# A change to a kernel

A Trainium2 kernel in raw Bass. Each change is traced through the code before it is run; then its result is given, and at the end why.

## The inputs

From the reference program:

~~~python
D_MODEL = 1024
BATCH = 1
SEQ = 256
DEPTH = 2
N_MEM = 256
EPS = 1e-6
ROPE_THETA = 10000.0
ATT_HEADS = 8
ATT_KV_HEADS = 2
ATT_HEAD_DIM = D_MODEL // ATT_HEADS
IDX_HEADS = 4
IDX_DIM = 64
TOPK_MAX = 256
Q_BLOCK = 128
GDN_HEADS = 8
GDN_DK = 128
GDN_DV = 128
CONV_K = 4
CHUNK = 64
XATT_HEADS = 4
XATT_HEAD_DIM = D_MODEL // XATT_HEADS
FF_DIM = -(-8 * D_MODEL // (3 * 256)) * 256
A_Q = ATT_HEADS * ATT_HEAD_DIM
A_KV = ATT_KV_HEADS * ATT_HEAD_DIM
I_Q = IDX_HEADS * IDX_DIM
I_K = IDX_DIM
I_W = IDX_HEADS
B_QK = GDN_HEADS * GDN_DK
B_V = GDN_HEADS * GDN_DV
B_QKV = 2 * B_QK + B_V
B_A = GDN_HEADS
B_B = GDN_HEADS
G_A = A_Q
G_B = B_V
IN_SPLITS = (A_Q, A_KV, A_KV, I_Q, I_K, I_W, B_QKV, B_A, B_B, G_A, G_B)
IN_COLS = A_Q + 2 * A_KV + I_Q + I_K + I_W + B_QKV + B_A + B_B + G_A + G_B
kernel_name = "hybrid_dsa_gdn_parallel_block"
_drawn_inputs = setup_inputs
def setup_inputs(seed: int = 0) -> dict:
    key = jax.random.key(seed)
    ks = jax.random.split(key, 24)
    f32 = jnp.float32
    def dense(k, shape, fan_in):
        return jax.random.normal(k, shape, f32) * (fan_in ** -0.5)
    def gain(k):
        return 1.0 + 0.02 * jax.random.normal(k, (DEPTH, D_MODEL), f32)
    x = jax.random.normal(ks[0], (BATCH, SEQ, D_MODEL), f32)
    mem = jax.random.normal(ks[1], (BATCH, N_MEM, D_MODEL), f32)
    offsets = jax.random.randint(ks[2], (BATCH, 1), 0, 1024, dtype=jnp.int32)
    positions = offsets + jnp.arange(SEQ, dtype=jnp.int32)[None, :]
    dt = jnp.exp(jax.random.uniform(ks[6], (DEPTH, GDN_HEADS), f32,
                                    jnp.log(0.001), jnp.log(0.1)))
    return {
        "x": x,
        "mem": mem,
        "positions": positions,
        "norm_mix_pre": gain(ks[3]),
        "w_in": dense(ks[4], (DEPTH, D_MODEL, IN_COLS), D_MODEL),
        "conv_w": 0.5 * jax.random.normal(ks[5], (DEPTH, CONV_K, B_QKV), f32),
        "a_log": jnp.log(jax.random.uniform(ks[7], (DEPTH, GDN_HEADS), f32, 1.0, 16.0)),
        "dt_bias": dt + jnp.log(-jnp.expm1(-dt)),
        "gdn_norm": 1.0 + 0.02 * jax.random.normal(ks[8], (DEPTH, GDN_DV), f32),
        "w_out": dense(ks[9], (DEPTH, A_Q, D_MODEL), A_Q),
        "norm_mix_post": gain(ks[10]),
        "norm_x_pre": gain(ks[11]),
        "norm_mem": gain(ks[12]),
        "w_xq": dense(ks[13], (DEPTH, D_MODEL, D_MODEL), D_MODEL),
        "w_xkv": dense(ks[14], (DEPTH, D_MODEL, 2 * D_MODEL), D_MODEL),
        "w_xo": dense(ks[15], (DEPTH, D_MODEL, D_MODEL), D_MODEL),
        "norm_x_post": gain(ks[16]),
        "norm_ffn_pre": gain(ks[17]),
        "w_gu": dense(ks[18], (DEPTH, D_MODEL, 2 * FF_DIM), D_MODEL),
        "w_down": dense(ks[19], (DEPTH, FF_DIM, D_MODEL), FF_DIM),
        "norm_ffn_post": gain(ks[20]),
    }
def setup_inputs(seed=0):
    import zlib
    import numpy as np
    out = dict(_drawn_inputs(seed))
    spreads = {}
    factors = {'norm_x_pre': 3.009, 'norm_x_post': 2.948, 'norm_ffn_post': 3.622}
    for name, (base, spread) in spreads.items():
        noise = np.random.default_rng([zlib.crc32(name.encode()), seed]).standard_normal(out[name].shape)
        drawn = base * np.exp(spread * noise) if base else spread * noise
        out[name] = __import__('jax').numpy.asarray(drawn.astype(out[name].dtype))
    for name, factor in factors.items():
        out[name] = (out[name] * factor).astype(out[name].dtype)
    return out
~~~

## The kernel

This version passes the check below. Parts that the changes do not touch are left out, as marked.

~~~python
from contextlib import ExitStack
import numpy as np
import concourse.bass as bass
from concourse import mybir
ALU = mybir.AluOpType
ACT = mybir.ActivationFunctionType
AX_X = mybir.AxisListType.X
F32 = mybir.dt.float32
F32R = mybir.dt.float32r
BF16 = mybir.dt.bfloat16
I32 = mybir.dt.int32
P = 128
D = 1024
KT = D // P
S = 256
# ... lines 16 to 32 left out
COL = dict(zip(SIZES, np.cumsum([0] + list(SIZES.values())[:-1]).tolist()))
HALF = KT * P
FF_SLOTS = FF // 256
TOKENWISE = IDX_HEADS + 2 * G_HEADS
both = lambda part, *which: [(part, i, b) for i in which for b in range(2)]
# ... lines 38 to 49 left out
TOTAL = DEPTH * HALVES
HALF_AT = {key: n for n, key in enumerate(STREAM)}
BLOCK = 32
BLOCKS = P // BLOCK
MATS = TILES * G_HEADS
SOLVERS = MATS * BLOCKS
C_IDENT = 0
# ... lines 57 to 64 stand in the diff
TWO_PI_1 = 6.28125
TWO_PI_2 = 2029.0 / 2 ** 20
TWO_PI_3 = 2 * PI - TWO_PI_1 - TWO_PI_2
PI_BELOW = 3.1415925
TABLE_STEPS = 14
WARM_START = 16
WARM_NORM = (12, 2)
# ... lines 72 to 77 left out
        self.after = {}
        self.layer = 0
class Steps:
    def __init__(self, plan, sem, name):
        self.plan, self.sem, self.name, self.count = plan, sem, name, 0
    def mark(self, what):
        self.count += 1
        self.plan.marks[self.name, self.plan.layer, what] = self.count
        return 1
    def at(self, layer, what):
        return self.sem, self.plan.marks.get((self.name, layer, what), 1)
def program(nc, plan, x_in, mem_in, pos_in, weights, params, pre_gains, post_gains, consts, consts_b, m_dram, t_dram, out):
    with ExitStack() as ctx:
# ... lines 91 to 112 left out
        const_t = sb("const", N_CONST)
# ... lines 114 to 140 left out
        psum = ctx.enter_context(nc.psum_tensor("psum", [P, 8, 512], F32))
# ... lines 142 to 147 left out
        y_parts = feat(y_high_t), feat(y_low_t)
        ox = feat(ox_high_t), feat(ox_low_t)
        ff = tuple(ff_t[:, n:n + 3 * 512].rearrange("p (r k t) -> p r k t", r=3, k=2) for n in (0, 3 * 512))
        vx = vx_t[:, :].rearrange("p (c d) -> p c d", c=TILES)
        rope = rope_t[:, :].rearrange("p (w t) -> p w t", w=4)
        ident = const_t[:, C_IDENT:C_IDENT + P]
        after = const_t[:, C_AFTER:C_AFTER + P]
# ... lines 155 to 161 stand in the diff
        decay_bias = constb_t[:, P:5 * P]
        gates = gates_t[:, :].rearrange("p (k t) -> p k t", t=S)
        conv = conv_t[:, :].rearrange("p (k t) -> p k t", t=S)
        th = th_t[:, :].rearrange("p (b n) -> p b n", b=2)
        sq = sq_t[:, :].rearrange("p (b n) -> p b n", b=2)
        grp = lambda t: t[:, 0:2048].rearrange("p (g h n) -> p g h n", g=4, h=4)
        decay, attn, m_up = grp(decay_t), grp(attn_t), grp(m_t)
# ... lines 169 to 176 left out
        t_up = grp(ra_t)
        q = gates_t[:, 0:2048].rearrange("p (h t) -> p h t", h=HEADS)
        pt0 = rb_t[:, :].rearrange("p (h t) -> p h t", h=HEADS)
        t_low = grp(rb_t)
        p0 = y_t[:, 0:1024].rearrange("p (h s) -> p h s", h=HEADS)
        pt1 = rc_t[:, :].rearrange("p (h t) -> p h t", h=HEADS)
        prod = rc_t[:, :].rearrange("p (g h n) -> p g h n", g=4, h=4)
        g_after = vx_t[:, :].rearrange("p (c h n) -> p c h n", c=TILES, h=G_HEADS)
        rhs = grp(vx_t)
        m_block = vx_t[0:SOLVERS, 1024:2048].rearrange("p (j i) -> p j i", j=BLOCK)
        t_block = sq_t[0:SOLVERS, :].rearrange("p (j i) -> p j i", j=BLOCK)
        t_block_low = sq_t[SOLVERS:2 * SOLVERS, :].rearrange("p (i j) -> p i j", i=BLOCK)
        t_psum = psum[0:SOLVERS, 5:7, :].rearrange("p b (j i) -> p (b j) i", i=BLOCK)
        t_diagonal = psum[0:SOLVERS, 5:7, :].rearrange("p b n -> p (b n)")[:, 0::BLOCK + 1]
# ... lines 191 to 209 left out
        ss2a, more = tiny(2), tiny(2)
# ... lines 211 to 213 left out
        two = lambda: tiny(16).rearrange("p (c h) -> p c h", c=TILES)
# ... lines 215 to 243 left out
        pe_gdn = steps("pe_gdn")
# ... lines 245 to 251 left out
        act_gdn = steps("act_gdn")
# ... lines 253 to 259 left out
        dve_gdn = steps("dve_gdn")
# ... lines 261 to 270 left out
        def bank(what):
            return psum[:, plan.banks.get((plan.layer, what), 0), :]
        angles = y_t[:, 2 * S:6 * S].rearrange("p (w t) -> p w t", w=4)
        def tap(k, block):
            col = R_CONV + 24 * k + block
            return param_t[:, col:col + 1]
        def mem_turned(k):
            return psum[:, 4 + k // 2, (k % 2) * S:(k % 2 + 1) * S]
        def junk(c):
            return (sq_t, th_t)[c][:, :]
        def y_tile(c):
            return psum[:, 4 + 2 * c:6 + 2 * c, :].rearrange("p b n -> p (b n)")
        def cols(ap, n):
            m = ap.shape[-1]
# ... lines 285 to 292 stand in the diff
                if n >= HIGHS:
                    act.wait_ge(slots.sem, n - HIGHS + 1)
                nc.scalar.activation(high[:, n % HIGHS, :], raw[:, n % RAWS, :], ACT.Copy).then_inc(high_ready, 1)
                done[0] = n + 1
        def lows(eng, done, upto, mine):
            for n in range(done[0], min(upto, TOTAL)):
                k = n % RAWS
                if mine(n):
                    eng.wait_ge(high_ready, n + 1)
                    eng.tensor_tensor(low[:, k, :], raw[:, k, :], high[:, n % HIGHS, :].bitcast(F32), ALU.subtract).then_inc(low_ready[k], 1)
# ... lines 303 to 310 left out
        def blocks_of(t, b):
            return t[b * BLOCK:(b + 1) * BLOCK, :].rearrange("p (m n) -> p m n", m=MATS)[:, :, b * BLOCK:(b + 1) * BLOCK]
        def blocks_in(dram, b):
            return bass.AP(dram.tensor, b * MATS * BLOCK * BLOCK, [[BLOCK, BLOCK], [BLOCK * BLOCK, MATS], [1, BLOCK]])
        def ahead(what, extra):
            return plan.after.get((plan.layer, what), 0) + extra
        block = ctx.enter_context(nc.Block())
        @block.sync
        def _(sp):
# ... lines 320 to 326 left out
            sp.dma_start(const_t[:, N_FIRST:], consts[:, N_FIRST:]).then_inc(masks_loaded, 16)
# ... lines 328 to 331 left out
            for c in range(TILES):
                for half in range(2):
                    part = slice(512 * half, 512 * half + 512)
# ... lines 335 to 338 left out
        def _(pe):
# ... lines 340 to 343 left out
            for c in range(TILES):
                pe.wait_ge(mem_dve, c + 1)
                for k in range(KT):
                    tr = pe.transpose(mem_turned(k)[:, c * P:(c + 1) * P], mem_block(kx_t)[:, c, k * P:(k + 1) * P], ident)
                    if c == 1 and k % 2 == 1:
                        tr.then_inc(mem_pe, 1)
            for layer in range(DEPTH):
# ... lines 351 to 354 left out
                def mark(done, what):
                    plan.after[layer, what] = used[0]
                    return done.mark(what)
                def claim(what, reader, banks=range(7)):
                    b = min(banks, key=lambda b: ((b - turn[0]) % 8))
                    turn[0] = (b + 1) % 8
                    if b in last:
                        pe.wait_ge(*last[b][0].at(layer, last[b][1]))
                    last[b] = reader
                    plan.banks[layer, what] = b
                    return psum[:, b, :]
# ... lines 366 to 384 left out
                def wide(key, act, reader, banks=range(7), waits={}):
                    o = claim(key, reader, banks)
                    for b in range(2):
                        mm = wide_half(o[:, b * S:(b + 1) * S], HALF_AT[key + (b,)], act, {} if b else waits)
                        mm.then_inc(slots.sem, mark(slots, key if b else (key, "first")))
# ... lines 390 to 392 left out
                def tall(part, i, act, outs, halves=range(2)):
                    for b in halves:
# ... lines 395 to 402 left out
                        mm.then_inc(slots.sem, mark(slots, (part, i) if b else ((part, i), "first")))
                def tall_end(part, i, act, outs):
                    w = []
                    for c in range(TILES):
                        for b in range(2):
# ... lines 408 to 413 left out
                            if c == 1:
                                mm.then_inc(slots.sem, mark(slots, (part, i) if b else ((part, i), "first")))
# ... lines 416 to 421 left out
                def norm_transposes(which):
                    for c in range(TILES):
                        if which == "ffn":
                            keep_busy(WARM_NORM[c], 1)
                        for half in range(2):
# ... lines 427 to 431 left out
                            for k in range(4):
                                b = 4 * half + k
                                tr = pe.transpose(o[:, k * P:(k + 1) * P], xn[:, c, b * P:(b + 1) * P], ident)
                            tr.then_inc(pe_t.sem, mark(pe_t, what))
# ... lines 436 to 446 left out
                for c in range(TILES):
                    tr = pe.transpose(o[:, c * TOKENWISE:(c + 1) * TOKENWISE], small_feat[:, c * P:(c + 1) * P], ident[0:TOKENWISE, 0:TOKENWISE])
                tr.then_inc(pe_t.sem, mark(pe_t, "small_tok"))
                o = claim(("v", 0), (act_copy, "v"))
                for b in range(2):
# ... lines 452 to 458 left out
                    mm.then_inc(slots.sem, mark(slots, ("v", 0) if b else ("v", "first")))
# ... lines 460 to 480 left out
                def gram(kind, g, other, banks):
# ... lines 482 to 488 left out
                    mm.then_inc(pe_gdn.sem, mark(pe_gdn, what))
                pe.wait_ge(masks_loaded, 32)
                for c in range(TILES):
                    pe.wait_ge(*dve_gate.at(layer, ("g_after", c)))
                    for hh in range(2):
# ... lines 494 to 499 left out
                        mm.then_inc(pe_gdn.sem, mark(pe_gdn, what))
                pe.matmul(misc[:, 32:40], after, g_tok[:, 0, :], start=True, stop=True)
                pe.matmul(misc[:, 40:48], upto, g_tok[:, 1, :], start=True, stop=True)\
                    .then_inc(pe_gdn.sem, mark(pe_gdn, "g_sums"))
                def squares(j):
# ... lines 505 to 511 left out
                    mm.then_inc(pe_gdn.sem, mark(pe_gdn, ("squares", j)))
# ... lines 513 to 528 left out
                pe.wait_ge(*act_gdn.at(layer, "e_cum"))
# ... lines 530 to 532 left out
                def softmax_transposes():
                    for j in range(HEADS // 2):
                        what = ("pt0", j)
                        o = claim(what, (act_att, what), (j,))
                        pe.wait_ge(*act_att.at(layer, ("p", 0, j // 2)))
                        pe.wait_ge(*act_att.at(layer, ("p", 1, j)))
                        for i in range(2):
                            pe.transpose(o[:, i * S:i * S + P], p0[:, 2 * j + i, :], ident)
                            tr = pe.transpose(o[:, i * S + P:(i + 1) * S], p1[:, 2 * j + i, 0:P], ident)
                        tr.then_inc(pe_att.sem, mark(pe_att, what))
                    for j in range(HEADS // 4):
                        what = ("pt1", j)
                        o = claim(what, (act_att, what), (j,))
                        for i in range(4):
                            tr = pe.transpose(o[:, i * P:(i + 1) * P], p1[:, 4 * j + i, P:S], ident)
                        tr.then_inc(pe_att.sem, mark(pe_att, what))
# ... lines 549 to 557 left out
                hold("t_block", (5, 6), (act_gdn, "t_block"))
# ... lines 559 to 563 left out
                def attended():
                    pe.wait_ge(*act_att.at(layer, ("pt1", 1)))
                    pe.wait_ge(*act_copy.at(layer, "v"))
                    for j in range(HEADS // 2):
                        what = ("att", j)
                        grp_kv = 2 * j // (HEADS // KV_HEADS)
                        o = claim(what, (dve_att, what), beside)
# ... lines 571 to 576 left out
                for g in range(4):
# ... lines 578 to 582 left out
                    o = claim(what, (dve_gdn, what), beside)
                    if g == 0:
                        pe.wait_ge(*dve_conv.at(layer, ("silu", 11)))
                    for i in range(4):
                        tr = pe.transpose(o[:, i * P:(i + 1) * P], conv[:, 16 + 4 * hh + i, c * P:(c + 1) * P], ident)
                    tr.then_inc(pe_gdn.sem, mark(pe_gdn, what))
                for hh in range(2):
                    what = ("k_tok", hh)
                    o = claim(what, (dve_gdn, what), beside)
                    for i in range(4):
# ... lines 593 to 630 stand in the diff
                for g in range(4):
                    what = ("t_up", 64, g)
                    o = claim(what, (act_gdn, what))
                    pe.wait_ge(*dve_gdn.at(layer, ("t_low", 64, g)))
                    for i in range(4):
                        tr = pe.transpose(o[0:64, i * 64:(i + 1) * 64], t_low[64:P, g, i, 0:64], ident[64:P, 64:P])
                    tr.then_inc(pe_gdn.sem, mark(pe_gdn, what))
                def solve(g):
                    what = ("solved", g)
                    o = claim(what, (dve_gdn, ("v_new", g)), range(4))
                    pe.wait_ge(*act_gdn.at(layer, ("t_up", 64, g)))
                    pe.wait_ge(*dve_gdn.at(layer, ("v_tok" if g < 2 else "rhs", g)))
                    for i in range(4):
                        mm = pe.matmul(o[:, i * P:(i + 1) * P], t_up[:, g, i, :], rhs[:, g, i, :], start=True, stop=True)
                    mm.then_inc(pe_gdn.sem, mark(pe_gdn, what))
                def read_out(g):
                    what = ("o", g)
                    o = claim(what, (dve_gdn, ("o_norm", g)), (4 + g,))
                    for i in range(4):
                        mm = pe.matmul(o[:, i * P:(i + 1) * P], attn[:, g, i, :], v_new[:, g, i, :], start=True, stop=True)
                    mm.then_inc(pe_gdn.sem, mark(pe_gdn, what))
                for g in range(2):
                    solve(g)
                for g in range(2):
                    what = ("state", g)
                    o = claim(what, (act_gdn, what), range(4))
# ... lines 657 to 660 left out
                    mm.then_inc(pe_gdn.sem, mark(pe_gdn, what))
                for g in range(2):
                    what = ("ks", g)
                    o = claim(what, (dve_gdn, what), range(4))
                    pe.wait_ge(*act_gdn.at(layer, ("state", g)))
# ... lines 666 to 668 left out
                    mm.then_inc(pe_gdn.sem, mark(pe_gdn, what))
                for g in range(2):
                    read_out(g)
                for g in range(2):
                    what = ("qs", g)
                    o = claim(what, (dve_gdn, what), range(4))
# ... lines 675 to 677 left out
                    mm.then_inc(pe_gdn.sem, mark(pe_gdn, what))
# ... lines 679 to 686 left out
                for j in range(G_HEADS // 2):
                    what = ("yb", j)
                    o = claim(what, (dve_part, ("y_low", j)), ((4, 6, 5, 7)[j],))
# ... lines 690 to 692 left out
                    for i in range(2):
                        hd = 2 * j + i
                        for c in range(TILES):
                            tr = pe.transpose(o[:, i * S + c * P:i * S + (c + 1) * P], o_tok[:, 2 * c + hd // 4, hd % 4, :], ident)
                    tr.then_inc(pe_gdn.sem, mark(pe_gdn, what))
# ... lines 698 to 728 left out
                def cross_transposes(hd):
# ... lines 730 to 732 left out
                    for b in range(2):
                        for c in range(TILES):
                            tr = pe.transpose(o[:, b * S + c * P:b * S + (c + 1) * P], px[:, c, hd, b * P:(b + 1) * P], ident)
                    tr.then_inc(pe_x.sem, mark(pe_x, what))
# ... lines 737 to 775 left out
                def down(i):
                    pe.wait_ge(*dve_part.at(layer, ("ff_low", i)))
                    for k in range(2):
# ... lines 779 to 783 left out
                        mm.then_inc(slots.sem, mark(slots, ("down", i) if k else (("down", i), "first")))
                def down_end(i):
                    pe.wait_ge(*dve_part.at(layer, ("ff_low", i)))
                    w = []
                    for c in range(TILES):
                        for half in range(2):
                            for k in range(2):
# ... lines 791 to 794 left out
                                if c == 1 and half == 1:
                                    mm.then_inc(slots.sem, mark(slots, ("down", i) if k else (("down", i), "first")))
                            if (c, half) != (1, 1):
                                mm.then_inc(pe_out.sem, mark(pe_out, ("down", c, half)))
                def first_gate():
# ... lines 800 to 810 left out
                    mm.then_inc(slots.sem, mark(slots, (("gate", 0), "first")))
# ... lines 812 to 824 left out
        def _(act):
            act.dma_start(const_t[:, 0:N_FIRST], consts[:, 0:N_FIRST]).then_inc(consts_loaded, 16)
# ... lines 827 to 846 left out
            for layer in range(DEPTH):
# ... lines 848 to 910 left out
                def copy(out, src, producer, what, done, name, **kw):
                    high_parts(ahead(what, 3))
                    act.wait_ge(*producer.at(layer, what))
                    nc.scalar.activation(out, src, ACT.Copy, **kw).then_inc(done.sem, done.mark(name))
# ... lines 915 to 918 left out
                if layer == 0:
                    for j in range(4):
                        act.wait_ge(mem_low_ready, 2 * j + 2)
                        nc.scalar.activation(flat(mem_feat[:, 2 * j:2 * j + 2, :]), psum[:, 4 + j, :], ACT.Copy).then_inc(mem_act, 1)
# ... lines 923 to 937 left out
                nc.scalar.activation(beta, small[:, :, 12:20], ACT.Tanh, scale=0.5).then_inc(act_gdn.sem, act_gdn.mark("beta"))
                nc.scalar.activation(a_exp, param_t[:, R_ALOG:R_ALOG + 8], ACT.Exp).then_inc(act_gdn.sem, act_gdn.mark("a"))
                act.wait_ge(*dve_gate.at(layer, "abs"))
                nc.scalar.activation(ga_e, ga_abs, ACT.Exp, scale=-1.0).then_inc(act_gdn.sem, act_gdn.mark("e"))
                act.wait_ge(*dve_gate.at(layer, "w"))
                nc.scalar.activation(ga_ln, ga_w, ACT.Ln).then_inc(act_gdn.sem, act_gdn.mark("ln"))
# ... lines 944 to 955 left out
                for c in range(TILES):
                    for hh in range(2):
                        what = ("decay", c, hh)
                        high_parts(ahead(what, 3))
                        act.wait_ge(*pe_gdn.at(layer, what))
                        nc.scalar.activation(flat(decay[:, 2 * c + hh, :, :]), bank(what), ACT.Exp).then_inc(act_gdn.sem, act_gdn.mark(what))
                act.wait_ge(*pe_gdn.at(layer, "g_sums"))
                nc.scalar.activation(e_last, psum[:, 7, 32:40], ACT.Exp).then_inc(act_gdn.sem, act_gdn.mark("e_last"))
                nc.scalar.activation(e_cum, psum[:, 7, 40:48], ACT.Exp).then_inc(act_gdn.sem, act_gdn.mark("e_cum"))
# ... lines 965 to 977 left out
                def conv_square(j):
                    act.wait_ge(*dve_conv.at(layer, ("silu", j)))
                    if j >= 2:
                        act.wait_ge(*pe_gdn.at(layer, ("squares", j - 2)))
# ... lines 982 to 1023 left out
                for j in range(HEADS // 2):
                    copy(flat(pt0[:, 2 * j:2 * j + 2, :]), bank(("pt0", j)), pe_att, ("pt0", j), act_att, ("pt0", j))
                high_parts(ahead(("bv", 2), 3))
                for j in range(HEADS // 4):
                    copy(flat(pt1[:, 4 * j:4 * j + 4, :]), bank(("pt1", j)), pe_att, ("pt1", j), act_att, ("pt1", j))
                for b in range(BLOCKS):
# ... lines 1030 to 1032 left out
                act.wait_ge(m_stored, 16 * BLOCKS * (layer + 1))
                act.wait_ge(*pe_gdn.at(layer, ("decay", 1, 1)))
                act.dma_start(vx_t[0:SOLVERS, 1024:2048], m_dram).then_inc(m_gathered, 16)
                def gate(part, i, block0):
                    high_parts(ahead((part, i), 3))
                    act.wait_ge(*slots.at(layer, (part, i)))
                    nc.scalar.activation(flat(gates[:, block0 + 2 * i:block0 + 2 * i + 2, :]), bank((part, i)), ACT.Tanh, scale=0.5)\
# ... lines 1040 to 1042 left out
                for i in range(4):
                    gate("gb", i, 8)
                    if i == 0:
                        act.wait_ge(*dve_gdn.at(layer, "t_block"))
                        nc.scalar.activation(t_block_low, t_psum.rearrange("p j i -> p i j"), ACT.Copy).then_inc(act_gdn.sem, act_gdn.mark("t_block_low"))
                        high_parts(ahead(("gb", 1), 1))
                        act.wait_ge(*act_gdn.at(layer, "t_block_low"))
                        act.dma_start(t_dram[SOLVERS:2 * SOLVERS, :], sq_t[SOLVERS:2 * SOLVERS, :]).then_inc(low_stored, 16)
                        nc.scalar.activation(t_block, t_psum, ACT.Copy).then_inc(act_gdn.sem, act_gdn.mark("t_block"))
                        act.wait_ge(*act_gdn.at(layer, "t_block"))
                        act.dma_start(t_dram[0:SOLVERS, :], sq_t[0:SOLVERS, :]).then_inc(up_stored, 16)
                    if i == 1:
                        act.wait_ge(low_stored, 16 * (layer + 1))
                        act.wait_ge(zeros_ready, 2 * (layer + 1))
                        for b in range(BLOCKS):
                            act.dma_start(blocks_of(rb_t, b), blocks_in(t_dram, BLOCKS + b)).then_inc(low_loaded, 16)
                    if i == 2:
# ... lines 1060 to 1067 stand in the diff
                         pe_gdn, ("t_up", 64, g), act_gdn, ("t_up", 64, g))
                mem_highs(1)
                load_gain(0)
                for g in range(2):
                    copy(flat(state[:, 4 * g:4 * g + 4, :]), bank(("state", g)), pe_gdn, ("state", g), act_gdn, ("state", g))
                for g in range(4):
                    high_parts(ahead(("o", g), 3))
# ... lines 1075 to 1077 left out
                    else:
                        act.wait_ge(*pe_gdn.at(layer, ("o", g)))
                        act.wait_ge(*dve_gdn.at(layer, ("rhs", 2 + g)))
                    nc.scalar.activation(th[:, g % 2, :], bank(("o", g)), ACT.Square).then_inc(act_gdn.sem, act_gdn.mark(("o_sq", g)))
                keys_half_out(1)
                keys_out(3)
                for j in range(G_HEADS // 2):
                    act.wait_ge(*dve_gdn.at(layer, ("y", j)))
                    nc.scalar.activation(flat(y_parts[0][:, 2 * j:2 * j + 2, :]), bank(("yb", j)), ACT.Copy)\
# ... lines 1087 to 1092 left out
                def cross_query(hd):
                    copy(flat(qx[:, 2 * hd:2 * hd + 2, :]), bank(("xq", hd)), slots, ("xq", hd), act_copy, ("xq", hd), scale=-X_DH ** -0.5)
# ... lines 1095 to 1101 left out
                def cross_transposed(hd):
                    copy(pxt[:, :, hd, :], bank(("xpt", hd)).rearrange("p (b t) -> p b t", b=TILES), pe_x, ("xpt", hd), act_att, ("xpt", hd))
                def cross_out(hd):
                    copy(flat(ox[0][:, 2 * hd:2 * hd + 2, :]), bank(("ox", hd)), pe_x, ("ox", hd), act_att, ("ox", hd))
# ... lines 1106 to 1219 left out
        def _(dve):
# ... lines 1221 to 1269 left out
            for layer in range(DEPTH):
# ... lines 1271 to 1274 left out
                def prenorm(which, row, between=None):
                    dve.wait_ge(pre_loaded, 16 * (3 * layer + row + 1))
# ... lines 1277 to 1284 left out
                    for c in range(TILES):
                        for half in range(2):
# ... lines 1287 to 1290 left out
                            V.tensor_tensor(h[1][:, to[0], to[1]], bank(what).rearrange("p (k t) -> p k t", k=4),
                                            h[0][:, to[0], to[1]].bitcast(F32), ALU.subtract).then_inc(dve_part.sem, dve_part.mark(("h_low", which, c, half)))
                def postnorm(part, product, row, final=False):
# ... lines 1294 to 1298 left out
                    if product != "down":
                        low_parts(ahead((product, 1), 2))
                        dve.wait_ge(gain_loaded, 16 * (3 * layer + row + 1))
# ... lines 1302 to 1304 left out
                    else:
                        low_parts(ahead((product, 0, 0), 1))
                        dve.wait_ge(gain_loaded, 16 * (3 * layer + row + 1))
# ... lines 1308 to 1359 left out
                link(V.tensor_copy(after_psum, after), dve_gate, "after")
# ... lines 1361 to 1364 left out
                dve.wait_ge(*act_gdn.at(layer, "e"))
# ... lines 1366 to 1369 left out
                dve.wait_ge(*act_gdn.at(layer, "ln"))
# ... lines 1371 to 1455 left out
                dve.wait_ge(*pe_gdn.at(layer, ("squares", 3)))
# ... lines 1457 to 1460 left out
                def gram(kind, g, dst, scale):
                    c, hh = g // 2, g % 2
                    low_parts(ahead((kind, g), 2))
                    dve.wait_ge(*act_gdn.at(layer, ("decay", c, hh)))
                    dve.wait_ge(*pe_gdn.at(layer, (kind, g)))
# ... lines 1466 to 1470 left out
                for j in (8, 9):
                    conv_step(j)
                    for g in (2 * j - 16, 2 * j - 15):
                        gram("kk", g, m_up, m_scale)
                conv_step(10)
                low_parts(ahead(("squares", 7), 2))
                dve.wait_ge(*pe_gdn.at(layer, ("squares", 7)))
                link(V.tensor_scalar(ss_kq[:, :, 8:16], ss_psum[:, :, 8:16], 4 * EPS, None, ALU.add), dve_gdn, "ss_q")
                dve.wait_ge(*pool_gdn.at(layer, "rk"))
                dve.wait_ge(*act_gdn.at(layer, "e_last"))
# ... lines 1481 to 1488 left out
                def eliminate(steps):
                    for k in steps:
                        n, m = k, BLOCK - 1 - k
                        rest = t_psum[:, 0:n, k + 1:BLOCK]
                        tmp = t_tmp[:, 0:n * m].rearrange("p (c i) -> p c i", c=n)
                        link(V.tensor_tensor(tmp, t_psum[:, 0:n, k:k + 1].broadcast_to([SOLVERS, n, m]),
                                             m_block[:, k:k + 1, k + 1:BLOCK].broadcast_to([SOLVERS, n, m]), ALU.mult), dve_gdn, ("outer", k))
                        ins = V.tensor_tensor(rest, rest, tmp, ALU.subtract)
                        link(ins, dve_gdn, "t_block" if k == BLOCK - 2 else ("rest", k))
                for g in range(4):
# ... lines 1499 to 1505 left out
                    for part in range(2):
                        low_parts(ahead(("kq", g), 2 + part))
                        first = 1 + 4 * (2 * g + part)
                        eliminate(range(first, min(first + 4, BLOCK - 1)))
                for j in range(HEADS // 2):
# ... lines 1511 to 1514 left out
                    V.scalar_tensor_tensor(out=flat(y[:, 2 * j:2 * j + 2, :]), in0=flat(gates[:, 2 * j:2 * j + 2, :]), scalar=1.0,
                                           in1=bank(("att", j)), op0=ALU.add, op1=ALU.mult).then_inc(dve_att.sem, dve_att.mark(("att", j)))
                def by_head(out, what, scale, name):
                    low_parts(ahead(what, 2))
                    dve.wait_ge(*pe_gdn.at(layer, what))
                    V.tensor_tensor(out, bank(what).rearrange("p (h n) -> p h n", h=4), cols(scale, P), ALU.mult)\
                        .then_inc(dve_gdn.sem, dve_gdn.mark(name))
                for g in range(4):
# ... lines 1523 to 1539 stand in the diff
                        .then_inc(dve_gdn.sem, dve_gdn.mark(("mt", 64, g)))
                for g in range(4):
                    dve.wait_ge(*pe_gdn.at(layer, ("tmt", 64, g)))
                    t = t_low[64:P, g, :, 0:64]
                    V.tensor_tensor(t, t, bank(("tmt", 64, g))[64:P, 0:256].rearrange("p (h n) -> p h n", h=4), ALU.subtract)\
                        .then_inc(dve_gdn.sem, dve_gdn.mark(("t_low", 64, g)))
                for g in range(2):
                    by_head(v_new[:, g, :, :], ("solved", g), d_k[:, 0, 4 * g:4 * g + 4], ("v_new", g))
                for g in range(2):
# ... lines 1549 to 1551 left out
                    V.tensor_tensor(rhs[:, 2 + g, :, :], rhs[:, 2 + g, :, :], pred, ALU.subtract).then_inc(dve_gdn.sem, dve_gdn.mark(("rhs", 2 + g)))
# ... lines 1553 to 1561 left out
                for g in range(4):
                    c, hh = g // 2, g % 2
                    s4 = slice(4 * hh, 4 * hh + 4)
                    if g == 3:
                        o_norm(0)
                    if g >= 2:
                        dve.wait_ge(*pe_gdn.at(layer, ("o", g)))
                        V.tensor_tensor(bank(("o", g)), bank(("o", g)), sq[:, g % 2, :], ALU.add)\
                            .then_inc(dve_gdn.sem, dve_gdn.mark(("o", g)))
                    dve.wait_ge(*act_gdn.at(layer, ("o_sq", g)))
# ... lines 1572 to 1576 left out
                def y_low(j):
                    dve.wait_ge(*act_part.at(layer, ("y", j)))
                    V.tensor_tensor(flat(y_parts[1][:, 2 * j:2 * j + 2, :]), bank(("yb", j)),
                                    flat(y_parts[0][:, 2 * j:2 * j + 2, :]).bitcast(F32), ALU.subtract).then_inc(dve_part.sem, dve_part.mark(("y_low", j)))
                for j in range(G_HEADS // 2):
                    low_parts(ahead(("yb", j), 2))
                    dve.wait_ge(*pe_gdn.at(layer, ("yb", j)))
                    dve.wait_ge(*act_gate.at(layer, ("gb", j)))
                    o = bank(("yb", j))
                    link(V.scalar_tensor_tensor(out=o, in0=flat(gates[:, 8 + 2 * j:10 + 2 * j, :]), scalar=1.0,
                                                in1=o, op0=ALU.add, op1=ALU.mult), dve_gdn, ("yb", j))
                    V.scalar_tensor_tensor(out=o, in0=o, scalar=half_gdn, in1=flat(y[:, 2 * j:2 * j + 2, :]), op0=ALU.mult, op1=ALU.add)\
# ... lines 1589 to 1604 left out
                def ox_low(hd):
                    low_parts(ahead(("ox", hd), 2))
                    dve.wait_ge(*act_att.at(layer, ("ox", hd)))
                    V.tensor_tensor(flat(ox[1][:, 2 * hd:2 * hd + 2, :]), bank(("ox", hd)), flat(ox[0][:, 2 * hd:2 * hd + 2, :]).bitcast(F32), ALU.subtract)\
# ... lines 1609 to 1619 left out
                for i in range(FF_SLOTS):
# ... lines 1621 to 1629 left out
                    V.tensor_tensor(ff[1][:, i % 3, :, :].rearrange("p k t -> p (k t)"), bank(("up", i)),
                                    ff[0][:, i % 3, :, :].rearrange("p k t -> p (k t)").bitcast(F32), ALU.subtract)\
# ... lines 1632 to 1639 left out
    return t[:, :].rearrange("p (c d) -> p c d", c=TILES)
def flat(ap):
    return ap.rearrange("p a b -> p (a b)")
def constants():
    i = np.arange(P)
    c = np.zeros((P, N_CONST), np.float32)
    c[:, C_IDENT:C_IDENT + P] = np.eye(P)
# ... lines 1647 to 1654 stand in the diff
        c[:, sgn] = np.where(i % d < d // 2, 1.0, -1.0)
    c[:, C_ONE] = 1.0
    c[:, C_EPS] = EPS
    c[:, C_NEGHALF:C_NEGHALF + 16] = -0.5
    b = np.zeros((P, 5 * P), np.float32)
    b[:, 0:P] = np.eye(P)
    b[:, P:] = np.tile(np.where(i[None, :] < i[:, None], NEG, 0.0), (1, 4))
    return c, b.astype(mybir.dt.np(BF16))
def lay_out(inputs):
    w = {k: np.asarray(v) for k, v in inputs.items()}
    stream = np.zeros((DEPTH, HALVES, P, HALF), np.float32)
    def blocks(m):
        return m.reshape(-1, P, m.shape[1]).transpose(1, 0, 2)
    for layer in range(DEPTH):
        w_in = w["w_in"][layer]
        part = lambda name: w_in[:, COL[name]:COL[name] + SIZES[name]]
        tokenwise = np.concatenate([part("iw"), part("ba"), part("bb")], 1)
# ... lines 1672 to 1675 left out
        for (name, i, b), n in HALF_AT.items():
            to = stream[layer, n]
            if name == "small":
                piece = blocks(np.concatenate([tokenwise, np.zeros((D, 64 - TOKENWISE), np.float32), part("ik")], 1))
                to.reshape(P, KT, P)[:, :, 0:piece.shape[2]] = piece
            elif name == "v":
                to[:] = blocks(part("v")[512 * b:512 * (b + 1)]).reshape(P, HALF)
            elif name == "down":
                to[:] = w["w_down"][layer][256 * i + P * b:256 * i + P * (b + 1)]
            elif name in tall:
                row = 512 * (i % 2) + 256 * b
                to[:] = blocks(tall[name][row:row + 256, 512 * (i // 2):512 * (i // 2 + 1)]).reshape(P, HALF)
            else:
                col = 256 * i + P * b
                to[:] = blocks(mats[name][:, col:col + P]).reshape(P, HALF)
    params = np.zeros((DEPTH + 1, P, N_PARAM), np.float32)
    for layer in range(DEPTH):
# ... lines 1693 to 1699 left out
    post = np.zeros((3 * DEPTH, D), np.float32)
    pre = np.zeros((3 * DEPTH + 1, D), np.float32)
    for layer in range(DEPTH):
        for row, name in enumerate(("norm_mix_pre", "norm_x_pre", "norm_ffn_pre")):
            pre[3 * layer + row] = w[name][layer]
        for row, name in enumerate(("norm_mix_post", "norm_x_post", "norm_ffn_post")):
            post[3 * layer + row] = w[name][layer]
    return stream.reshape(DEPTH * HALVES, P, HALF), params, pre, post
def kernel(**inputs):
# ... lines 1709 to 1712 left out
    arrays = {"x": np.asarray(inputs["x"])[0], "mem": np.asarray(inputs["mem"])[0], "positions": np.asarray(inputs["positions"]),
# ... lines 1714 to 1724 left out
~~~

## The check

Each version is built for the chip and then run in the instruction-level simulator with its race detector on. The run must end, and the outputs must be finite and agree with the reference within bounds. A version can fail by a data race, a semaphore race, a deadlock, NaN or inf, wrong values, a read of memory that it has not written, or a refusal by the build. The simulator fills memory that was never written with NaN and refuses most reads of bytes that still belong to an earlier tile.

## Change 1, to the kernel above

~~~diff
--- before.py
+++ after.py
@@ -57,8 +57,8 @@
 C_INV_A = P
 C_INV_I, C_SGN_A, C_SGN_I, C_ONE, C_EPS, C_NEGHALF = (C_INV_A + n for n in range(1, 7))
 N_FIRST = C_NEGHALF + 16
-C_AFTER, C_UPTO, C_IDXBIAS, C_LEVEL = (N_FIRST + n * P for n in range(4))
-N_CONST = C_LEVEL + 64
+C_AFTER, C_UPTO, C_IDXBIAS = (N_FIRST + n * P for n in range(3))
+N_CONST = C_IDXBIAS + P
 R_CONV, R_MEM, R_GDN, R_DT, R_ALOG = 0, 96, 104, 105, 113
 N_PARAM = 121
 PI = 3.141592653589793
@@ -155,7 +155,6 @@
         upto = const_t[:, C_UPTO:C_UPTO + P]
         idx_bias = const_t[:, C_IDXBIAS:C_IDXBIAS + P]
         one = const_t[:, C_ONE:C_ONE + 1]
-        level_mask = const_t[:, C_LEVEL:C_LEVEL + 64]
         eps_col = const_t[:, C_EPS:C_EPS + 1]
         neghalf = const_t[:, C_NEGHALF:C_NEGHALF + 16]
         ident_b = constb_t[:, 0:P]
@@ -285,8 +284,6 @@
             return ap.unsqueeze(2).broadcast_to([P, m, n])
         def heads(ap, m):
             return ap.unsqueeze(1).broadcast_to([P, m, ap.shape[-1]])
-        def even(t, s):
-            return t.rearrange("p h (b w c) -> p (h b) w c", w=2, c=s)[:, :, 0, :]
         def highs(act, done, upto):
             for n in range(done[0], min(upto, TOTAL)):
                 act.wait_ge(raw_loaded[n % RAWS], 16 * (n // RAWS + 1))
@@ -593,38 +590,44 @@
                         tr = pe.transpose(o[:, i * P:(i + 1) * P], conv[:, 4 * hh + i, 0:P], ident)
                     tr.then_inc(pe_gdn.sem, mark(pe_gdn, what))
                 pe.wait_ge(low_loaded, 16 * BLOCKS * (layer + 1))
-                for g in range(4):
-                    what = ("mt", 32, g)
-                    o = claim(what, (dve_gdn, what))
-                    for i in range(4):
-                        mm = pe.matmul(o[:, i * 64:(i + 1) * 64], m_up[:, g, i, :], even(t_low[:, g, i:i + 1, :], 32), start=True, stop=True)
-                    mm.then_inc(pe_gdn.sem, mark(pe_gdn, what))
+                def by_pair(what, reader, act):
+                    o = claim(what, reader)
+                    for n in range(8):
+                        g, i = 2 * what[2] + n // 4, n % 4
+                        for p in range(2):
+                            last_one = act(o, n, g, i, 2 * BLOCK * p, 2 * BLOCK * p + BLOCK)
+                    last_one.then_inc(pe_gdn.sem, mark(pe_gdn, what))
+                def at_rows(t, row, g, i, col):
+                    return t[row:row + BLOCK, g, i, col:col + BLOCK]
+                for hf in range(2):
+                    by_pair(("mt", 32, hf), (dve_gdn, ("mt", 32, hf)), lambda o, n, g, i, first, second: pe.matmul(
+                        o[second:second + BLOCK, n * BLOCK:(n + 1) * BLOCK], at_rows(m_up, first, g, i, second), at_rows(t_low, first, g, i, first), start=True, stop=True))
                 pe.wait_ge(up_loaded, 16 * BLOCKS * (layer + 1))
-                for g in range(4):
-                    what = ("tmt", 32, g)
-                    o = claim(what, (dve_gdn, ("t_low", 32, g)))
-                    pe.wait_ge(*dve_gdn.at(layer, ("mt", 32, g)))
-                    for i in range(4):
-                        mm = pe.matmul(o[:, i * 64:(i + 1) * 64], t_up[:, g, i, :], prod[:, g, i, :], start=True, stop=True)
-                    mm.then_inc(pe_gdn.sem, mark(pe_gdn, what))
-                for g in range(4):
-                    what = ("t_up", 32, g)
-                    o = claim(what, (act_gdn, what))
-                    pe.wait_ge(*dve_gdn.at(layer, ("t_low", 32, g)))
-                    for i in range(4):
-                        tr = pe.transpose(o[:, i * P:(i + 1) * P], t_low[:, g, i, :], ident)
-                    tr.then_inc(pe_gdn.sem, mark(pe_gdn, what))
-                for g in range(4):
-                    what = ("mt", 64, g)
-                    o = claim(what, (dve_gdn, what))
-                    for i in range(4):
-                        mm = pe.matmul(o[64:P, i * 64:(i + 1) * 64], m_up[0:64, g, i, 64:P], t_low[0:64, g, i, 0:64], start=True, stop=True)
-                    mm.then_inc(pe_gdn.sem, mark(pe_gdn, what))
+                for hf in range(2):
+                    pe.wait_ge(*dve_gdn.at(layer, ("mt", 32, hf)))
+                    by_pair(("tmt", 32, hf), (dve_gdn, ("t_low", 32, hf)), lambda o, n, g, i, first, second: pe.matmul(
+                        o[second:second + BLOCK, n * BLOCK:(n + 1) * BLOCK], at_rows(t_up, second, g, i, second), at_rows(prod, second, g, i, 0), start=True, stop=True))
+                for hf in range(2):
+                    pe.wait_ge(*dve_gdn.at(layer, ("t_low", 32, hf)))
+                    for p in range(2):
+                        what = ("t_up", 32, hf, p)
+                        o = claim(what, (act_gdn, what))
+                        for n in range(8):
+                            g, i, first = 2 * hf + n // 4, n % 4, 2 * BLOCK * p
+                            second = first + BLOCK
+                            tr = pe.transpose(o[0:BLOCK, n * BLOCK:(n + 1) * BLOCK], at_rows(t_low, second, g, i, first), ident[second:second + BLOCK, second:second + BLOCK])
+                        tr.then_inc(pe_gdn.sem, mark(pe_gdn, what))
+                    for g in (2 * hf, 2 * hf + 1):
+                        what = ("mt", 64, g)
+                        o = claim(what, (dve_gdn, what))
+                        for i in range(4):
+                            mm = pe.matmul(o[64:P, i * 64:(i + 1) * 64], m_up[0:64, g, i, 64:P], t_low[0:64, g, i, 0:64], start=True, stop=True)
+                        mm.then_inc(pe_gdn.sem, mark(pe_gdn, what))
                 for g in range(4):
                     what = ("tmt", 64, g)
                     o = claim(what, (dve_gdn, ("t_low", 64, g)))
                     pe.wait_ge(*dve_gdn.at(layer, ("mt", 64, g)))
-                    pe.wait_ge(*act_gdn.at(layer, ("t_up", 32, g)))
+                    pe.wait_ge(*act_gdn.at(layer, ("t_up", 32, g // 2, 1)))
                     for i in range(4):
                         mm = pe.matmul(o[64:P, i * 64:(i + 1) * 64], t_up[64:P, g, i, 64:P], prod[64:P, g, i, :], start=True, stop=True)
                     mm.then_inc(pe_gdn.sem, mark(pe_gdn, what))
@@ -1060,8 +1063,11 @@
                         act.wait_ge(up_stored, 16 * (layer + 1))
                         for b in range(BLOCKS):
                             act.dma_start(blocks_of(ra_t, b), blocks_in(t_dram, b)).then_inc(up_loaded, 16)
-                for g in range(4):
-                    copy(flat(t_up[:, g, :, :]), bank(("t_up", 32, g)), pe_gdn, ("t_up", 32, g), act_gdn, ("t_up", 32, g))
+                for hf in range(2):
+                    for p in range(2):
+                        what, first = ("t_up", 32, hf, p), 2 * BLOCK * p
+                        copy(t_up[first:first + BLOCK, 2 * hf:2 * hf + 2, :, first + BLOCK:first + 2 * BLOCK],
+                             bank(what)[0:BLOCK, 0:256].rearrange("p (g h n) -> p g h n", g=2, h=4), pe_gdn, what, act_gdn, what)
                 mem_highs(0)
                 for g in range(4):
                     copy(t_up[0:64, g, :, 64:P], bank(("t_up", 64, g))[0:64, 0:256].rearrange("p (h n) -> p h n", h=4),
@@ -1523,17 +1529,21 @@
                     by_head(rhs[:, g, :, :], ("v_tok", g), v_scale[:, g // 2, 4 * (g % 2):4 * (g % 2) + 4], ("v_tok", g))
                 for g in range(2):
                     by_head(k_dec[:, 4 * g:4 * g + 4, :], ("k_tok", g), k_scale0[:, 4 * g:4 * g + 4], ("k_tok", g))
-                for g in range(4):
-                    low_parts(ahead(("mt", 32, g), 2))
-                    dve.wait_ge(*pe_gdn.at(layer, ("mt", 32, g)))
-                    V.tensor_tensor(prod[:, g, :, :], bank(("mt", 32, g))[:, 0:256].rearrange("p (h n) -> p h n", h=4),
-                                    heads(level_mask, 4), ALU.mult).then_inc(dve_gdn.sem, dve_gdn.mark(("mt", 32, g)))
-                for g in range(4):
-                    low_parts(ahead(("tmt", 32, g), 2))
-                    dve.wait_ge(*pe_gdn.at(layer, ("tmt", 32, g)))
-                    t = even(t_low[:, g, :, :], 32)
-                    V.tensor_tensor(t, t, bank(("tmt", 32, g))[:, 0:256].rearrange("p (b c) -> p b c", c=32), ALU.subtract)\
-                        .then_inc(dve_gdn.sem, dve_gdn.mark(("t_low", 32, g)))
+                blocks = lambda what, rows: bank(what)[rows, 0:256].rearrange("p (g h n) -> p g h n", g=2, h=4)
+                for hf in range(2):
+                    low_parts(ahead(("mt", 32, hf), 2))
+                    dve.wait_ge(*pe_gdn.at(layer, ("mt", 32, hf)))
+                    for second in (BLOCK, 3 * BLOCK):
+                        rows = slice(second, second + BLOCK)
+                        V.tensor_copy(prod[rows, 2 * hf:2 * hf + 2, :, 0:BLOCK], blocks(("mt", 32, hf), rows))\
+                            .then_inc(dve_gdn.sem, dve_gdn.mark(("mt", 32, hf) if second > BLOCK else ("mt_first", hf)))
+                for hf in range(2):
+                    low_parts(ahead(("tmt", 32, hf), 2))
+                    dve.wait_ge(*pe_gdn.at(layer, ("tmt", 32, hf)))
+                    for second in (BLOCK, 3 * BLOCK):
+                        rows = slice(second, second + BLOCK)
+                        V.tensor_scalar(t_low[rows, 2 * hf:2 * hf + 2, :, second - BLOCK:second], blocks(("tmt", 32, hf), rows), -1.0, None, ALU.mult)\
+                            .then_inc(dve_gdn.sem, dve_gdn.mark(("t_low", 32, hf) if second > BLOCK else ("t_low_first", hf)))
                 for g in range(4):
                     dve.wait_ge(*pe_gdn.at(layer, ("mt", 64, g)))
                     V.tensor_copy(prod[64:P, g, :, :], bank(("mt", 64, g))[64:P, 0:256].rearrange("p (h n) -> p h n", h=4))\
@@ -1647,8 +1657,6 @@
     c[:, C_AFTER:C_AFTER + P] = i[:, None] > i[None, :]
     c[:, C_UPTO:C_UPTO + P] = i[:, None] <= i[None, :]
     c[:, C_IDXBIAS:C_IDXBIAS + P] = np.where(i[None, :] > i[:, None], NEG, 0.0)
-    k = np.concatenate([np.arange(2 * BLOCK * b, 2 * BLOCK * b + BLOCK) for b in range(BLOCKS // 2)])
-    c[:, C_LEVEL:C_LEVEL + 64] = i[:, None] // BLOCK == k[None, :] // BLOCK + 1
     for col, sgn, d in ((C_INV_A, C_SGN_A, DH), (C_INV_I, C_SGN_I, IDX_DIM)):
         inv = np.float32(THETA) ** (-np.arange(d // 2, dtype=np.float32) * np.float32(2) / np.float32(d))
         c[:, col] = inv[i % (d // 2)]
~~~

### Trace

**Step 1: the hunks in order.**
- Constants: `C_LEVEL` goes and `N_CONST` falls from `C_LEVEL + 64` to `C_IDXBIAS + P`. `const_t` and the `consts` array shrink.
- View `level_mask` and helper `even` go.
- PE: `("mt", 32, g)` and `("tmt", 32, g)` go from four full-width groups to two halves `hf` of 32x32 products. `("t_up", 32, g)` becomes `("t_up", 32, hf, p)`. `("mt", 64, g)` moves inside the `hf` loop. The `tmt 64` wait names the new key.
- ACT: four whole copies into `t_up` become four copies of off-diagonal blocks.
- DVE: masked multiply and subtract become a copy into `prod` and a multiply by -1 into `t_low`, each as two 32-row instructions.
- `constants()`: the level mask goes.

**Step 2: constants.** The second load is `const_t[:, N_FIRST:]` from `consts[:, N_FIRST:]`, so both sides follow `N_CONST`. The removed columns were last, so no other column moves. Printed users of `level_mask` and `even` are all removed. Left-out lines cannot be checked for another user.

**Step 3: algebra of `mt 32`.** For p=0, first=0 and second=32; for p=1, 64 and 96. The output is `o[second:second+32, n*32:(n+1)*32]` from `m_up[first rows, second cols]` transposed times `t_low[first rows, first cols]`. The old product summed over all 128 rows, but columns of block `first` in `t_low` were nonzero only in rows `first`, and the mask kept rows `second`. The same block results. Trips: hf=0, n=0 gives g=0, i=0, columns 0:32; n=5 gives g=1, i=1, columns 160:192; hf=1, n=7 gives g=3, i=3, columns 224:256. The DVE view `(g h n)` with g=2, h=4 over 256 columns has n=32, so column n*32 is (n//4, n%4). The indices agree.

**Step 4: algebra of `tmt 32`.** It takes `t_up[second, second]` and `prod[second rows, g, i, 0:32]`. DVE writes `prod[rows, 2*hf:2*hf+2, :, 0:BLOCK]` for rows 32:64 and 96:128, precisely those read. The result goes negated to `t_low[rows, ..., second - BLOCK:second]`, which is columns 0:32 or 64:96. The old form subtracted from that block, which had to be zero for the block-diagonal inverse, so minus the product is the same value.

**Step 5: are these matmuls legal?** Contraction 32 starts at partitions 0, 64 (`mt`) or 32, 96 (`tmt`), and outputs start at 32 and 96. The Trainium skill's TensorE page allows row and column tiles at 0/32/64/96. Each output is 32 columns and the eight fill 256 fp32, half a bank. The transposes use `ident[second:second+32, second:second+32]`, a true 32x32 identity on the same partitions as the data.

**Step 6: do two row tiles collide in one bank?** In `by_pair`, p alternates, so row tiles 0 and 64 (then 32 and 96) write one bank and may overlap. The PSUM page quotes a vendor guide that different row tiles may not access one bank together, while its measured collision is for one bank × quadrant, and its rule guards by bank × quadrant. Here p=0 always writes quadrant 1 and p=1 always quadrant 3. Within one quadrant the row tile is constant. For `t_up`, both p write partitions 0:32, and there `o = claim(what, ...)` is inside `for p`, giving each row tile its own bank. By the measured rule this closes; the vendor sentence read strictly leaves some risk.

**Step 7: accumulate flags.** Every product uses `start=True, stop=True`, and nothing accumulates. Clearing the bits of a quadrant does not erase data of earlier columns.

**Step 8: DVE marks.** For second=32, `second > BLOCK` is false, so `("mt_first", hf)` is marked; for 96, `("mt", 32, hf)`. PE waits for the later count, and DVE is strict FIFO, so both increments are in. `t_low_first` works alike. The bank readers registered by `claim` are these later marks, so reuse waits for both reads.

**Step 9: `t_up` blocks formerly rewritten whole.** The old copy overwrote all of `t_up`; now diagonals come from the DMA and every block that neither the DMA nor an ACT copy writes must be zero before. ACT waits `zeros_ready, 2 * (layer + 1)` before the loads. The zeroing itself is left out. The old `tmt 32` multiplied full `t_up` by `prod` and subtracted on every row, so rows 32:64 and 96:128 had to be zero off the diagonal, and other rows at least free of NaN. Could rows 64:96, columns 0:64 hold garbage, now read by `solve`? No printed line suggests a partial zeroing; the count of two fits `ra_t` and `rb_t`.

**Step 10: ACT copies.** Source partitions 0:32 go to `t_up[first:first+32, ..., first+32:first+64]`: rows 0:32, columns 32:64, and rows 64:96, columns 96:128. That is the transpose of the new `t_low` blocks. Shapes are [32,2,4,32] on both sides. Partition 0 to 64 is a shift like the existing `t_block_low` copy from `t_psum`. `tmt 32` reads only diagonal blocks of `t_up`, so no overlap arises with these writes.

**Step 11: readers of the new blocks.** `mt 64` for g reads `t_low[0:64, g, i, 0:64]` after the wait on `("t_low", 32, hf)` with hf = g//2. `tmt 64` reads `t_up[64:P, 64:P]` after `("t_up", 32, g // 2, 1)`, the p=1 copy. `solve` waits for `("t_up", 64, g)`, later on ACT than all four copies.

**Step 12: reuse of `prod`.** The `mt 64` copy overwrites `prod[64:P, g]`, including rows 96:128 read by `tmt 32`. It waits on `pe_gdn` at `("mt", 64, g)`, which follows both `tmt 32` marks on PE, and matmuls complete in program order. This is ordered. DVE's hf=1 write to `t_low` touches g=2,3 while PE transposes g=0,1, so those bytes differ.

**Step 13: deadlock over banks.** With seven banks from b: mt b, b+1; tmt b+2, b+3; t_up b+4, b+5; mt64 b+6, b; t_up b+1, b+2; mt64 b+3, b+4; tmt64 b+5, b+6, b, b+1. `mt64` 3 waits for ACT copy (0,0), whose transposes came earlier; `tmt64` 3 waits for copy (1,0), also earlier. DVE order mt, t_low, mt64, t_low64 follows PE production. ACT order (0,0), (0,1), (1,0), (1,1) matches. No cycle appears. The later fixed banks of `read_out` and of the `("yb", j)` transposes still go through `claim`.

**Step 14: names.** Each new key that `ahead` or `bank` reads has a `claim` and a `mark` on PE, so `ahead` and `bank` resolve. `at` falls back to 1 for a missing key, which would hide a stale name in left-out lines; printed lines hold none. The lambdas do not use `hf`; it reaches `by_pair` through `what`, so it is bound correctly.

**Step 15: weighing.** No failure is established. The riskiest access is two row tiles writing one bank, closed by outputs at `o[second:second + BLOCK, ...]` lying in different quadrants; next is the reliance on zeros in `t_up`, closed by the `zeros_ready` wait. The forecast is a pass, with a PSUM conflict as the leading alternative.

Verdict before the run: it passes the check (chance of passing: 80 in 100).

### Result

The version passed the check. It also gave the right result on a Trainium2 chip.

## Why change 1 passed

A near version failed with a data race:

~~~text
PsumBankConflict: PSUM bank conflict (core 0): PE WRITE(psum) and the earlier PE WRITE(psum) both use PSUM bank 2, partitions 0-31, and nothing orders them: the earlier instruction is PE instruction #1737 and engine PE is only synchronized with PE instructions through #1720. PSUM collision: two Tensor Engine matmuls from different row tiles (stationary operands at SBUF partitions 32 and 96, tiling mode 32x128) write the same PSUM bank quadrant (partitions 0-31 and 0-31) without ordering. The PE array runs different row tiles of one tiling mode concurrently; on trn2 this is NRT error 1004 (PSUM_COLLISION) at 4 or more fp32 columns per matmul and silently wrong sums at 1-2 columns.
[cut]
~~~

From that version to this one (the hunks that bear on the fault; one other is left out):

~~~diff
--- before.py
+++ after.py
@@ -610,6 +610,12 @@
                 for hf in range(2):
                     pe.wait_ge(*dve_gdn.at(layer, ("t_low", 32, hf)))
-                    by_pair(("t_up", 32, hf), (act_gdn, ("t_up", 32, hf)), lambda o, n, g, i, first, second: pe.transpose(
-                        o[0:BLOCK, (first * 4 + n * BLOCK):(first * 4 + (n + 1) * BLOCK)], at_rows(t_low, second, g, i, first), ident[second:second + BLOCK, second:second + BLOCK]))
+                    for p in range(2):
+                        what = ("t_up", 32, hf, p)
+                        o = claim(what, (act_gdn, what))
+                        for n in range(8):
+                            g, i, first = 2 * hf + n // 4, n % 4, 2 * BLOCK * p
+                            second = first + BLOCK
+                            tr = pe.transpose(o[0:BLOCK, n * BLOCK:(n + 1) * BLOCK], at_rows(t_low, second, g, i, first), ident[second:second + BLOCK, second:second + BLOCK])
+                        tr.then_inc(pe_gdn.sem, mark(pe_gdn, what))
                     for g in (2 * hf, 2 * hf + 1):
                         what = ("mt", 64, g)
@@ -1059,8 +1065,8 @@
                             act.dma_start(blocks_of(ra_t, b), blocks_in(t_dram, b)).then_inc(up_loaded, 16)
                 for hf in range(2):
-                    for first in (0, 2 * BLOCK):
+                    for p in range(2):
+                        what, first = ("t_up", 32, hf, p), 2 * BLOCK * p
                         copy(t_up[first:first + BLOCK, 2 * hf:2 * hf + 2, :, first + BLOCK:first + 2 * BLOCK],
-                             bank(("t_up", 32, hf))[0:BLOCK, 4 * first:4 * first + 256].rearrange("p (g h n) -> p g h n", g=2, h=4),
-                             pe_gdn, ("t_up", 32, hf), act_gdn, ("t_up", 32, hf) if first else ("t_up_first", hf))
+                             bank(what)[0:BLOCK, 0:256].rearrange("p (g h n) -> p g h n", g=2, h=4), pe_gdn, what, act_gdn, what)
                 mem_highs(0)
                 for g in range(4):
~~~

The closest danger was PE writing one PSUM bank quadrant from two row tiles. The `("t_up", 32, hf, p)` transposes read `t_low` rows 32:64 for p=0 and 96:128 for p=1, yet both write `o[0:BLOCK, ...]`, partitions 0-31. Here `o = claim(what, (act_gdn, what))` stands inside `for p in range(2)`, so each row tile gets its own bank. ACT reads each through `bank(what)`.

The near version sent these transposes through `by_pair`: one claim, with p alternating. Columns `first * 4 + n * BLOCK` put p=0 in 0:256 and p=1 in 256:512 of one bank. The message names stationary operands at partitions 32 and 96, bank 2 and partitions 0-31, which fit these transposes and no other instruction that the change prints. Disjoint columns did not help.

The rule is in the message and the PSUM page: different row tiles of one tiling mode must not write one bank quadrant unordered.

The products still in `by_pair` also mix row tiles in one bank, but `o[second:second + BLOCK, ...]` puts them on partitions 32-63 and 96-127. This version passed the checker and gave the right result on a chip.

The trace in hindsight. Step 6 decided it: it saw that both p write partitions 0:32 and closed that with the claim inside `for p`, and it separated the `by_pair` products by quadrant. The doubt left there, from the guide's stricter wording about a whole bank, is settled for these products by the pass and the chip result. Step 9 rested on left-out zeroing of `t_up` and `t_low`; the finite, correct output bears its inference out. Steps 2 and 14 left unseen users of removed or stale names open; the build and run show none that breaks the result. The recounted bank rotation in step 13 stands.

To carry over. When full-height matmuls or transposes are split into 32-row pieces, list for each PSUM bank the operand's start partition and the output quadrant. Two different row tiles of one tiling mode must not write one bank quadrant unordered, even when their columns are disjoint.
